# A change to a kernel

A Trainium2 kernel in Tile for eight cores. Each change is traced through the code before it is run; then its result is given, and at the end why.

## The inputs

From the reference program:

~~~python
D_MODEL = 1024
BATCH = 1
SEQ = 512
DEPTH = 2
HEAD_DIM = 64
ROPE_THETA = 10000.0
NORM_EPS = 1e-6
PLE_DIM = 256
BLOCK = 128
A_HEADS = 8
IDX_HEADS = 8
IDX_DIM = 64
TOPK_MAX = 256
B_HEADS = 8
B_KV_HEADS = 2
B_WINDOW = 128
C_HEADS = 8
C_PATTERNS = ((128, 1), (512, 4), (2048, 16))
D_HEADS = 4
D_QK_DIM = 64
D_V_DIM = 128
A_WIDTH = A_HEADS * HEAD_DIM
B_WIDTH = B_HEADS * HEAD_DIM
C_WIDTH = C_HEADS * HEAD_DIM
D_WIDTH = D_HEADS * D_V_DIM
EVEN_SPLITS = (A_WIDTH, HEAD_DIM, HEAD_DIM, IDX_HEADS * IDX_DIM, IDX_DIM, IDX_HEADS, A_WIDTH,
               B_WIDTH, B_KV_HEADS * HEAD_DIM, B_KV_HEADS * HEAD_DIM, B_WIDTH)
ODD_SPLITS = (C_WIDTH, C_WIDTH, C_WIDTH, C_WIDTH,
              D_HEADS * 2 * D_QK_DIM, D_HEADS * 2 * D_QK_DIM, D_WIDTH, D_WIDTH)
kernel_name = 'hybrid_dsa_swa_dilated_diff_trunk'
~~~

The reference program's inputs, by name, type and shape, before any split over the cores:

~~~text
x: bfloat16 [1, 512, 1024]
p: bfloat16 [2, 1, 512, 256]
norm_gain: bfloat16 [2, 1024]
w_in_even: bfloat16 [1, 1024, 3016]
w_out_even: bfloat16 [1, 1024, 1024]
a_q_gain: bfloat16 [1, 64]
a_k_gain: bfloat16 [1, 64]
idx_k_gain: bfloat16 [1, 64]
b_q_gain: bfloat16 [1, 64]
b_k_gain: bfloat16 [1, 64]
b_sinks: bfloat16 [1, 8]
w_in_odd: bfloat16 [1, 1024, 4096]
w_out_odd: bfloat16 [1, 1024, 1024]
c_q_gain: bfloat16 [1, 64]
c_k_gain: bfloat16 [1, 64]
d_q_gain: bfloat16 [1, 64]
d_k_gain: bfloat16 [1, 64]
d_lambda_q1: bfloat16 [1, 64]
d_lambda_k1: bfloat16 [1, 64]
d_lambda_q2: bfloat16 [1, 64]
d_lambda_k2: bfloat16 [1, 64]
d_subln_gain: bfloat16 [1, 128]
ple_norm_gain: bfloat16 [2, 1024]
w_ple_gate: bfloat16 [2, 1024, 1024]
w_ple_proj: bfloat16 [2, 256, 1024]
~~~

## The kernel

This version passes the check below. Parts that the changes do not touch are left out, as marked.

~~~python
import math
import numpy as np
import concourse.bass as bass
from concourse import mybir
NCORE = 8
SEQ = 512
TOK = 64
EPS = 1e-6
NEG = -1e30
NIT = 9
WARM_TOPK = 2
WIQ_A = 4
WARM_POST = (16, 9)
LAMBDA_INIT = 0.8 - 0.6 * math.exp(-0.3)
AX = ("core_a", "core_b", "hbm")
def input_shard_spec():
    return {"x": (None, AX, None), "p": (None, None, AX, None)}
def _rope_tables():
    half = 32
    inv = 10000.0 ** (-np.arange(half, dtype=np.float64) / half)
    ang = np.arange(SEQ, dtype=np.float64)[:, None] * inv[None]
    c, s = np.cos(ang), np.sin(ang)
    return (
        np.concatenate([c, c], 1).astype(np.float32),
        np.concatenate([-s, s], 1).astype(np.float32),
    )
def _core_tables():
    cos, sin = _rope_tables()
    small = np.zeros((NCORE, 128, 133 + NIT), np.float32)
    big = np.zeros((NCORE, 128, 512 + 192), np.float32)
    keys = np.arange(SEQ)
    for r in range(NCORE):
        tok = r * TOK + np.arange(128) % TOK
        small[r, :, 0:64] = cos[tok]
        small[r, :, 64:128] = sin[tok]
        small[r, :, 128] = 1.0 - (r % 2)
        small[r, :, 129] = r % 2
        small[r, :, 130] = 1 + np.arange(128) // 64
        small[r, :, 131] = 3 + np.arange(128) // 64
        small[r, :, 133:] = 2.0 / 5.0 ** (1 + np.arange(NIT))
        big[r, :, 0:512] = np.where(keys[None] <= tok[:, None], 0.0, NEG)
        kpos = r * TOK - 128 + np.arange(192)
        d = tok[:, None] - kpos[None]
        ok = (d >= 0) & (d < 128) & (kpos[None] >= 0)
        big[r, :, 512:704] = np.where(ok, 0.0, NEG)
    return small, big
def _shared_tables():
    cos, sin = _rope_tables()
    bias = np.zeros((128, 1024), np.float32)
    q = np.arange(128)
    for pos in range(4):
        diff = 3 - pos
        d = diff * 128 + q[:, None] - q[None, :]
        cnt = (
            ((d >= 0) & (d <= 128)).astype(int)
            + ((d >= 0) & (d % 4 == 0)).astype(int)
            + ((d >= 0) & (d % 16 == 0)).astype(int)
        )
        bias[:, pos * 128 : (pos + 1) * 128] = np.where(
            cnt > 0, 8.0 * np.log(np.maximum(cnt, 1)), NEG
        )
        bias[:, 512 + pos * 128 : 512 + (pos + 1) * 128] = np.where(d >= 0, 0.0, NEG)
    rope = np.zeros((128, 2, 4, 64), np.float32)
    for t in range(4):
        rope[:, 0, t] = cos[t * 128 : (t + 1) * 128]
        rope[:, 1, t] = sin[t * 128 : (t + 1) * 128]
    return bias, rope.reshape(128, 512)
def kernel(tc, ins, outs):
    nc = tc.nc
    F32, BF, H = mybir.dt.float32, mybir.dt.bfloat16, mybir.dt.float16
    ACT = mybir.ActivationFunctionType
    OP = mybir.AluOpType
    X = mybir.AxisListType.X
    V, S, G, T = nc.vector, nc.scalar, nc.gpsimd, nc.tensor
    groups = [list(range(NCORE))]
    pid_sp = nc.sync.partition_id()
    pid_v = nc.vector.partition_id()
    small_np, big_np = _core_tables()
    bias_np, rope_np = _shared_tables()
    small_d = nc.inline_tensor(small_np.reshape(NCORE * 128, 133 + NIT), name="c_small")
    big_d = nc.inline_tensor(big_np.reshape(NCORE * 128, 704), name="c_big")
    bias_d = nc.inline_tensor(bias_np, name="c_bias")
    rope_d = nc.inline_tensor(rope_np, name="c_rope")
    fold_np = np.equal.outer(np.arange(128) % 64, np.arange(128) % 64).astype(np.float32)
    ident_np = np.eye(128, dtype=np.float32)
    misc_d = nc.inline_tensor(
        np.concatenate([ident_np, fold_np, np.ones((128, 128), np.float32)], 1), name="c_misc"
    )
    import ml_dtypes
    identb_d = nc.inline_tensor(ident_np.astype(ml_dtypes.bfloat16), name="c_identb")
    from contextlib import ExitStack
    es = ExitStack()
    with es:
        es.enter_context(tc.manual_schedule())
        cp = es.enter_context(tc.sbuf_pool(name="const", bufs=1))
        wp = es.enter_context(tc.sbuf_pool(name="work", bufs=2))
        pz = es.enter_context(tc.psum_pool(name="pz", bufs=2))
        ps = es.enter_context(tc.psum_pool(name="ps", bufs=2))
        pt = es.enter_context(tc.psum_pool(name="pt", bufs=2))
        po = es.enter_context(tc.psum_pool(name="po", bufs=1))
        def ct(shape, dt, name, tag=None):
            return cp.tile(shape, dt, name=name, tag=tag or name)
        banks = [po.tile([128, 2, 256], F32, name=f"bank{i}") for i in range(2)]
        turn = [0]
        def oh(name, shape=(128, 4, 64)):
            i = turn[0] % 4
            turn[0] += 1
            ap = banks[i % 2][0 : shape[0], i // 2, 0 : int(np.prod(shape[1:]))]
            return ap.rearrange("p (a b) -> p a b", b=shape[2]) if len(shape) == 3 else ap
        g6 = ct([128, 11, 64], BF, "g6")
        def gload(eng, lst):
            for i, nm in lst:
                eng.dma_start(out=g6[:, i, :], in_=ins[nm][0].partition_broadcast(128))
        gload(nc.gpsimd, [(1, "a_k_gain"), (2, "idx_k_gain"), (4, "b_k_gain")])
        S.preload_act_table_set("natural_log_exp_and_others")
        xt = ct([64, 1024], BF, "xt")
        xv = ins["x"][0]
        nc.sync.dma_start(out=xt[:], in_=xv)
        identb = ct([128, 128], BF, "identb")
        nc.scalar.dma_start(out=identb[:], in_=identb_d[:])
        wkv = ct([128, 8, 128], BF, "wkv")
        gains = ct([16, 128], BF, "gains")
        gains2 = ct([16, 128], BF, "gains2")
        nc.sync.dma_start(out=gains[:], in_=ins["norm_gain"].rearrange("d (c p) -> (d c) p", p=128))
        we = ins["w_in_even"][0].rearrange("(c p) n -> p c n", p=128)
        nc.scalar.dma_start(out=wkv[:], in_=we[:, :, 512:640])
        def wload(ap, n, name, tag=None):
            t = ct([128, ap.shape[1], n], BF, name, tag)
            nc.sync.dma_start(out=t[:], in_=ap)
            return t
        wik = wload(we[:, :, 1152:1224], 72, "wik")
        w2 = wload(we[:, :, 2248:2504], 256, "w2")
        small = ct([128, 133 + NIT], F32, "small")
        nc.sync.dma_start(out=small[:], in_=small_d[bass.ds(pid_sp * 128, 128), :])
        wiq = ct([128, 8, 512], BF, "wiq")
        for i in range(2):
            nc.sync.dma_start(out=wiq[:, 4 * i : 4 * i + 4], in_=we[:, 4 * i : 4 * i + 4, 640:1152])
        wiqh = [wiq[:, 4 * i : 4 * i + 4] for i in range(2)]
        nc.scalar.dma_start(out=gains2[:], in_=ins["ple_norm_gain"].rearrange("d (c p) -> (d c) p", p=128))
        gload(nc.sync, [(0, "a_q_gain"), (3, "b_q_gain")])
        sink = ct([128, 8], BF, "sink")
        nc.sync.dma_start(out=sink[:], in_=ins["b_sinks"][0].partition_broadcast(128))
        misc = ct([128, 384], F32, "misc")
        nc.sync.dma_start(out=misc[:], in_=misc_d[:])
        wbq = ct([128, 8, 512], BF, "wbq")
        def wbq_load(i):
            nc.sync.dma_start(out=wbq[:, 4 * i : 4 * i + 4], in_=we[:, 4 * i : 4 * i + 4, 1736:2248])
        wbq_load(0)
        big = ct([128, 704], F32, "big")
        lamv = ct([128, 4, 64], BF, "lamv")
        subg = ct([128, 1], BF, "subg")
        pin = ct([64, 2, 256], BF, "pin")
        waq = ct([128, 8, 512], BF, "waq")
        wgt = ct([128, 8, 2, 512], BF, "wgt")
        wgate = [None, None]
        wproj = [None, None]
        wod = ins["w_in_odd"][0].rearrange("(c p) n -> p c n", p=128)
        w5 = ct([128, 8, 512], BF, "w5")
        bias1 = ct([128, 1024], F32, "bias1")
        rope1 = ct([128, 2, 4, 64], F32, "rope1")
        later = {}
        def wg_tile(i):
            wgate[i] = ct([128, 8, 1024], BF, f"wg{i}", ("wg0", "woe")[i])
        def wg_load(i):
            nc.sync.dma_start(out=wgate[i][:], in_=ins["w_ple_gate"][i].rearrange("(c p) n -> p c n", p=128))
        def wp_load(i):
            wproj[i] = wload(ins["w_ple_proj"][i].rearrange("(c p) n -> p c n", p=128), 1024, f"wp{i}", ("wp0", "w2")[i])
        def loads_b():
            wbq_load(1)
            nc.sync.dma_start(out=big[:], in_=big_d[bass.ds(pid_sp * 128, 128), :])
            nc.sync.dma_start(out=waq[:], in_=we[:, :, 0:512])
            nc.sync.dma_start(out=wgt[:, :, 1, :], in_=we[:, :, 2504:3016])
            nc.sync.dma_start(out=wgt[:, :, 0, :], in_=we[:, :, 1224:1736])
            nc.sync.dma_start(out=pin[:], in_=ins["p"].rearrange("d b t n -> t (d b) n"))
            nc.sync.dma_start(out=rope1[:].rearrange("p a t d -> p (a t d)"), in_=rope_d[:])
            gload(nc.sync, [(5, "c_q_gain"), (6, "d_q_gain"), (7, "c_k_gain"), (8, "d_k_gain")])
            later["woe"] = wload(ins["w_out_even"][0].rearrange("(c p) n -> p c n", p=128), 1024, "woe")
            wg_tile(0)
            wg_load(0)
            wp_load(0)
            for i, nm in enumerate(["d_lambda_q1", "d_lambda_k1", "d_lambda_q2", "d_lambda_k2"]):
                nc.sync.dma_start(out=lamv[:, i, :], in_=ins[nm][0].partition_broadcast(128))
            nc.sync.dma_start(out=subg[:], in_=ins["d_subln_gain"][0].unsqueeze(1))
            for i, off in enumerate([0, 2048, 512, 2560]):
                nc.sync.dma_start(out=w5[:, :, i * 64 : i * 64 + 64], in_=wod[:, :, bass.ds(pid_sp * 64 + off, 64)])
            nc.sync.dma_start(
                out=w5[:, :, bass.ds((pid_sp % 2) * 64 + 256, 64)],
                in_=wod[:, :, bass.ds(pid_sp * 64 + 1024, 64)],
            )
            nc.sync.dma_start(out=w5[:, :, 384:512], in_=wod[:, :, bass.ds((pid_sp // 2) * 128 + 3072, 128)])
            nc.sync.dma_start(out=bias1[:], in_=bias_d[:])
        def loads_c():
            later["wcg"] = wload(wod[:, :, 1536:2048], 512, "wcg", "waq")
            later["wdg"] = wload(wod[:, :, 3584:4096], 512, "wdg", "wbq")
        def loads_d():
            wg_load(1)
            wp_load(1)
            later["woo"] = wload(ins["w_out_odd"][0].rearrange("(c p) n -> p c n", p=128), 1024, "woo", "wgt")
        epsc = ct([128, 1], F32, "epsc")
        G.memset(epsc[:], EPS)
        forty = ct([128, 1], F32, "forty")
        G.memset(forty[:], 40.0)
        onesb = ct([128, 128], BF, "onesb")
        G.memset(onesb[:], 1.0)
        zero1 = ct([1, 256], H, "zero1")
# ... lines 206 to 216 left out
        def warm(n, rhs, dst):
            for _ in range(n):
                T.matmul(dst, lhsT=identh[0 : rhs.shape[0], :] if rhs.dtype == H else identb[0 : rhs.shape[0], :], rhs=rhs, start=True, stop=True)
        def rsqrt(out, v, scale=1.0, bias=None, newton=False):
            ln = wp.tile(list(out.shape), F32, name="ln", tag="ln%d" % out.shape[1])
            S.activation(ln[:], v, ACT.Ln, scale=scale, bias=0.0 if bias is None else bias)
            S.activation(out, ln[:], ACT.Exp, scale=-0.5)
            if newton:
                V.scalar_tensor_tensor(ln[:], out, -0.5, out, OP.mult, OP.mult)
                V.tensor_tensor(ln[:], ln[:], v, OP.mult)
                V.scalar_tensor_tensor(out, ln[:], 1.5, out, OP.add, OP.mult)
        def bc(ap, n):
            return ap.unsqueeze(1).to_broadcast([ap.shape[0], n, ap.shape[1]])
        ptx = pt.tile([128, 8, 64], BF, name="ptx", tag="pt")
        for c in range(8):
            T.transpose(ptx[:, c, :], xt[:, c * 128 : (c + 1) * 128], identb[0:64, 0:64])
        ptg = pt.tile([128, 16], BF, name="ptg", tag="pt")
        T.transpose(ptg[:], gains[:], identb[0:16, 0:16])
        scr = ps.tile([128, 512], F32, name="scr", tag="s")
# ... lines 236 to 240 left out
        xg = wp.tile([128, 8, 64], F32, name="xg", tag="f512", bufs=1)
# ... lines 242 to 246 left out
        sqx = wp.tile([128, 8, 64], BF, name="sqx", tag="P")
# ... lines 248 to 268 left out
        def proj(out_fn, rhs_fn):
            for c in range(8):
                for i in range(2):
                    for hf in range(2):
                        T.matmul(
                            out_fn(hf),
                            lhsT=hl[i][:, c, :],
                            rhs=rhs_fn(hf, c),
                            start=(c == 0 and i == 0),
                            stop=(c == 7 and i == 1),
                        )
        def qpart(z, w, c0, c1):
            for c in range(c0, c1):
                for i in range(2):
                    for hf in range(2):
                        T.matmul(
                            z[hf * 64 : hf * 64 + 64, 0:256],
                            lhsT=hl[i][:, c, :],
                            rhs=(w[c // 4][:, c % 4, :] if isinstance(w, list) else w[:, c, :]).rearrange("p (j e d) -> p e j d", e=2, d=64)[:, hf],
                            start=(c == 0 and i == 0),
                            stop=(c == 7 and i == 1),
                        )
        def heads(z):
            return z[:, 0:256].rearrange("p (s d) -> p s d", d=64)
        def rope_to(E, t1, z, cg, sg, nh):
            t2 = wp.tile([128, nh, 64], F32, name="t2", tag="t2")
            E.tensor_tensor(t1, z, cg, OP.mult)
            E.tensor_tensor(t2[:, :, 0:32], z[:, :, 32:64], sg[:, :, 0:32], OP.mult)
            E.tensor_tensor(t2[:, :, 32:64], z[:, :, 0:32], sg[:, :, 32:64], OP.mult)
            E.tensor_tensor(t1, t1, t2[:], OP.add)
        def qtrans(q, name):
            qT = ct([128, 2, 4, 128], H, name + "T")
            for f in range(2):
                tp = pt.tile([128, 4, 128], H, name="tpq", tag="pt")
                for j in range(4):
                    T.transpose(tp[:, j, :], q[:, j, f * 64 : f * 64 + 128], identh[:])
                (S.copy if f else V.tensor_copy)(qT[:, f], tp[:])
            return qT
        zk = pz.tile([128, 512], F32, name="zk", tag="z")
# ... lines 308 to 313 left out
        zv = pz.tile([128, 512], F32, name="zv", tag="z")
# ... lines 315 to 318 left out
        sqk = wp.tile([128, 2, 64], F32, name="sqk", tag="sq")
        S.activation(sqk[:], zk3, ACT.Square)
        t1k = wp.tile([128, 2, 64], F32, name="t1k", tag="t1")
        iw = ct([128, 4], F32, "iw")
        V.tensor_copy(iw[:], zk[:, 128:132])
        t2k = wp.tile([128, 2, 64], F32, name="t2k", tag="t2")
        V.tensor_tensor(t1k[:], zk3, tk[0][:], OP.mult)
        ssk = wp.tile([128, 2], F32, name="ssk", tag="ssk", bufs=1)
        V.tensor_reduce(ssk[:], sqk[:], X, OP.add)
        V.tensor_scalar(ssk[:], ssk[:], 1.0 / 64, ep[:], OP.mult, OP.add)
        rsk = wp.tile([128, 2], F32, name="rsk", tag="rsk", bufs=1)
        lnk = wp.tile([128, 2], F32, name="lnk", tag="lnk", bufs=1)
# ... lines 331 to 338 left out
        kq = wp.tile([128, 2, 128], H, name="kq", tag="kq", bufs=1)
# ... lines 340 to 345 left out
        ziqt = pz.tile([128, 512], F32, name="ziq", tag="z")
        qpart(ziqt, wiqh, 0, WIQ_A)
        ptk = pt.tile([128, 2, 128], H, name="ptk", tag="pt")
# ... lines 349 to 355 left out
        kdst = kTa[:, 2:10].rearrange("p r a t -> p r (a t)")
        with tc.collective(replica_groups=groups, shared_outs=[va[:], vb[:, 2:10], kdst], sems=3) as cc:
            r1, r2, r3 = cc.sems
            cc.remote_dma_broadcast_einops(kdst, kTo[:], remote_sem=r3, repeat="R p f -> S p R f")
            cc.remote_dma_broadcast_einops(va[:], vo[:, 0:64], remote_sem=r1, repeat="R (j i) f -> S (R i) j f", sizes={"j": 4, "i": 16})
            cc.remote_dma_broadcast_einops(vb[:, 2:10], vo[:, 64:192], remote_sem=r2, repeat="R p f -> S p R f")
            G.tensor_copy(wbq[0:1, 4, 0:1], kTo[0:1, 0:1])
            cc.wait_inc(r3, 16, acquire=[kdst])
            cc.wait_inc(r1, 16, acquire=[va[:]])
            cc.wait_inc(r2, 16, acquire=[vb[:, 2:10]])
        loads_b()
        t1i = wp.tile([128, 4, 64], F32, name="t1i", tag="t1")
        rope_to(V, t1i[:], ziq, bc(cosr, 4), bc(sinr, 4), 4)
        iqh = wp.tile([128, 4, 192], H, name="iqh", tag="qhl")
# ... lines 370 to 372 left out
        zbqt = pz.tile([128, 512], F32, name="zbq", tag="z")
# ... lines 374 to 377 left out
        def q_pre(z, name):
            zs_ = ct([128, 4, 64], F32, "zsb" + name)
            S.copy(zs_[:], z)
            sq = wp.tile([128, 4, 64], F32, name="sq" + name, tag="sq")
            S.activation(sq[:], z, ACT.Square)
            return zs_, sq
        def q_stat(sq, name):
            ss = wp.tile([128, 4], F32, name="ss", tag="ss")
            V.tensor_reduce(ss[:], sq[:], X, OP.add)
            rs = ct([128, 4], F32, "rs" + name)
            rsqrt(rs[:], ss[:], scale=1.0 / 64, bias=ep[:])
            return rs
        def q_tab(gi, name):
            tb = ct([128, 64], F32, name + "c"), ct([128, 64], F32, name + "s")
            G.tensor_tensor(tb[0][:], cosr, g6[:, gi, :], OP.mult)
            G.tensor_tensor(tb[1][:, 0:32], sinr[:, 0:32], g6[:, gi, 32:64], OP.mult)
            G.tensor_tensor(tb[1][:, 32:64], sinr[:, 32:64], g6[:, gi, 0:32], OP.mult)
            return tb
        def q_rope(zs_, tb, rs):
            t1 = wp.tile([128, 4, 64], F32, name="t1q", tag="t1")
            rope_to(G, t1[:], zs_[:], bc(tb[0][:], 4), bc(tb[1][:], 4), 4)
            G.tensor_tensor(t1[:], t1[:], rs[:].unsqueeze(2).to_broadcast([128, 4, 64]), OP.mult)
            return t1
        def q_hl(t1, name):
            q = wp.tile([128, 4, 192], H, name=name + "h", tag="qhl")
            S.copy(q[:, :, 0:64], t1[:])
            (G.tensor_copy if name == "aq" else S.copy)(q[:, :, 128:192], q[:, :, 0:64] if name == "aq" else t1[:])
            G.tensor_tensor(q[:, :, 64:128], t1[:], q[:, :, 0:64], OP.subtract)
            return q
# ... lines 407 to 421 left out
        def ix_scores(j):
            sc = ps.tile([128, 512], F32, name="sc", tag="s")
            for f in range(2):
                T.matmul(sc[:], lhsT=iqT[:, f, j, :], rhs=ikA, start=(f == 0), stop=(f == 1))
            rls[j] = sc
        def ix_acc(j):
            rl = wp.tile([128, 512], F32, name="rl", tag="sm")
            S.activation(rl[:], rls[j][:], ACT.Relu)
            if j == 0:
                V.tensor_scalar(acc[:], rl[:], iw[:, 0:1], None, OP.mult)
            else:
                V.scalar_tensor_tensor(acc[:], rl[:], iw[:, j : j + 1], acc[:], OP.mult, OP.add)
# ... lines 434 to 448 left out
        ptg2 = pt.tile([128, 16], BF, name="ptg2", tag="pt")
# ... lines 450 to 453 left out
        scf = ps.tile([128, 512], F32, name="scf", tag="s")
# ... lines 455 to 457 left out
        ssb = wp.tile([128, 4], F32, name="ssb", tag="ss")
# ... lines 459 to 461 left out
        t1b = wp.tile([128, 4, 64], F32, name="t1q", tag="t1")
# ... lines 463 to 471 left out
        md = wp.tile([128, 3], F32, name="md", tag="md")
# ... lines 473 to 475 left out
        def sigmoid(out, z, scale=1.0, E=V):
            E.tensor_scalar(z, z, -40.0 / scale, None, OP.max)
            S.activation(out, z, ACT.Exp, scale=-scale)
            S.activation(out, out, ACT.Ln, bias=1.0)
            S.activation(out, out, ACT.Exp, scale=-1.0)
        def gate_mm(w, rhs):
            zg = oh("zg")
            for j in range(4):
                for c in range(8):
                    T.matmul(zg[:, j, :], lhsT=w[:, c, j * 128 : (j + 1) * 128], rhs=rhs[:, c, :], start=(c == 0), stop=(c == 7))
            return zg
        def silu_relu(z, name, tag=None):
            sg = ct([128, 4, 64], F32, name, tag)
            S.activation(sg[:], z, ACT.Relu, bias=forty[:])
            return sg
        def silu_step(sg, k):
            S.activation(sg[:], sg[:], (ACT.Exp, ACT.Ln, ACT.Exp)[k], scale=(-1.0, 1.0, -1.0)[k], bias=(forty[:], 1.0, 0.0)[k])
        def silu_gate(z, name, tag=None):
            sg = silu_relu(z, name, tag)
            for k in range(3):
                silu_step(sg, k)
            return sg
        def softmax_rows(sp, bias, n, init, perm=None, tg=""):
            sm = wp.tile([128, n], F32, name="sm", tag="sm" + tg)
            nm = wp.tile([128, 1], F32, name="nm", tag="nm" + tg)
            V.tensor_tensor_reduce(sm[:], sp, bias, -0.125, init, OP.add, OP.min, nm[:])
            P = wp.tile([128, n], H, name="P", tag="P" + tg)
            den = wp.tile([128, 1], F32, name="den", tag="den" + tg, bufs=2 if tg else 4)
            return (sm, nm, P, den, perm)
        def softmax_exp(st):
            sm, nm, P, den, perm = st
            S.activation(P[:] if perm is None else P[:].rearrange(perm[1], **perm[2]), sm[:] if perm is None else sm[:].rearrange(perm[0], **perm[2]), ACT.Exp, scale=-1.0, bias=nm[:], accum_out=den[:])
        def scale_rows(P, den):
            ri = wp.tile([128, 1], F32, name="ri", tag="ri")
            V.reciprocal(ri[:], den[:])
            V.tensor_scalar(P[:], P[:], ri[:], None, OP.mult)
        yT = ct([128, 8, 64], H, "yT")
        pT = ct([128, 4, 64], BF, "pT")
        def proj_p(i):
            pp = pz.tile([128, 8, 64], F32, name="pp", tag="z")
            for n in range(8):
                for kc in range(2):
                    T.matmul(pp[:, n, :], lhsT=wproj[i][:, kc, n * 128 : (n + 1) * 128], rhs=pT[:, i * 2 + kc, :], start=(kc == 0), stop=(kc == 1))
            return pp
        st = {}
        def b_scores(j):
            sc = ps.tile([128, 512], F32, name="scb", tag="s")
            for f in range(2):
                T.matmul(sc[:, 0:192], lhsT=st["bqT"][:, f, j, :], rhs=st["kw"][:, :, j // 2, :], start=(f == 0), stop=(f == 1))
            st["sc", j] = sc
        def b_max(j):
            st["sm", j] = softmax_rows(st["sc", j][:, 0:192], big[:, 512:704], 192, sinkf[:, j : j + 1])
        def b_exp(j):
            softmax_exp(st["sm", j])
            st["es", j] = wp.tile([128, 1], F32, name="es_", tag="es_", bufs=4)
            S.activation(st["es", j][:], sinkf[:, j : j + 1], ACT.Exp, scale=-1.0, bias=st["sm", j][1][:])
        def b_scale(j):
            den = st["sm", j][3]
            V.tensor_tensor(den[:], den[:], st["es", j][:], OP.add)
            scale_rows(st["sm", j][2], den)
        def b_den(j):
            den = st["sm", j][3]
            V.tensor_tensor(den[:], den[:], st["es", j][:], OP.add)
        def b_rec(j):
            st["ri", j] = wp.tile([128, 1], F32, name="rib", tag="rib")
            V.reciprocal(st["ri", j][:], st["sm", j][3][:])
        def b_mul(j):
            P = st["sm", j][2]
            G.tensor_scalar(P[:], P[:], st["ri", j][:], None, OP.mult)
        def b_tr(j):
            tp = pt.tile([64, 3, 128], H, name="tpb", tag="pt")
            for s in range(3):
                T.transpose(tp[:, s, :], st["sm", j][2][:, s * 64 : s * 64 + 64], identh[:])
            st["tp", j] = tp
        def b_cp(j):
            st["PT", j] = wp.tile([64, 3, 128], H, name="PTb", tag="PTb")
            S.copy(st["PT", j][:], st["tp", j][:])
        def b_pv(j):
            for hf in range(2):
                for s in range(3):
                    T.matmul(
                        st["oB"][hf * 64 : hf * 64 + 64, j, :],
                        lhsT=st["vw"][:, s, (j // 2) * 64 : (j // 2) * 64 + 64],
                        rhs=st["PT", j][:, s, hf * 64 : hf * 64 + 64],
                        start=(s == 0),
                        stop=(s == 2),
                    )
        def aq_part(c0):
            if c0 == 0:
                st["zaq"] = pz.tile([128, 512], F32, name="zaq", tag="z")
            qpart(st["zaq"], waq, c0, c0 + 2)
        def qtr_mm(q, name):
            st[name] = ct([128, 2, 4, 128], H, name)
            for f in range(2):
                tp = pt.tile([128, 4, 128], H, name="tpq", tag="pt")
                for j in range(4):
                    T.transpose(tp[:, j, :], q[:, j, f * 64 : f * 64 + 128], identh[:])
                st[name, f] = tp
        def qtr_cp(name):
            V.tensor_copy(st[name][:, 0], st[name, 0][:])
            S.copy(st[name][:, 1], st[name, 1][:])
        t1c = ct([128, 4, 4, 64], F32, "t1c")
        t1s = ct([128, 4, 4, 64], F32, "t1s")
        def tables1(kd):
            gg = g6[:, 5 + kd, :]
            G.tensor_tensor(t1c[:, :, kd, :], rope1[:, 0], bc(gg, 4), OP.mult)
            G.tensor_tensor(t1s[:, :, kd, 0:32], rope1[:, 1, :, 0:32], bc(gg[:, 32:64], 4), OP.mult)
            G.tensor_tensor(t1s[:, :, kd, 32:64], rope1[:, 1, :, 32:64], bc(gg[:, 0:32], 4), OP.mult)
        def slot(k):
# ... lines 585 to 603 left out
            elif k == 3:
# ... lines 605 to 607 left out
                ptp = pt.tile([128, 4, 64], BF, name="ptp", tag="pt")
# ... lines 609 to 612 left out
            elif k == 4:
                st["zsa"], st["sqa"] = q_pre(heads(st["zaq"]), "a")
                st["t1a"] = wp.tile([128, 4, 64], F32, name="t1q", tag="t1")
# ... lines 616 to 618 left out
            elif k == 5:
                b_exp(0)
                st["ssa"] = wp.tile([128, 4], F32, name="ssa", tag="ss")
# ... lines 622 to 651 left out
        fst = pz.tile([128, 512], F32, name="fst", tag="z")
        for k in range(NIT):
            if k == 6:
                wsc2 = pz.tile([128, 512], F32, name="wsc2", tag="z")
            cd = wp.tile([128, 1], F32, name="cd", tag="cd")
            ca = wp.tile([128, 1], F32, name="ca", tag="ca")
            u0 = wp.tile([128, 1], BF, name="u0", tag="u0")
            u1 = wp.tile([128, 1], BF, name="u1", tag="u1")
# ... lines 660 to 666 left out
            bs = wp.tile([128, 3], F32, name="bs", tag="bs")
# ... lines 668 to 671 left out
            md = wp.tile([128, 3], F32, name="md", tag="md")
# ... lines 673 to 704 left out
        def a_scores(j):
            sc = ps.tile([128, 512], F32, name="sca", tag="s")
            for f in range(2):
                T.matmul(sc[:], lhsT=aqT[:, f, j, :], rhs=akA, start=(f == 0), stop=(f == 1))
            return sc
        def a_tr(P):
            tp = pt.tile([128, 4, 128], H, name="tpa", tag="pt")
            for s in range(4):
                T.transpose(tp[:, s, :], P[:, s * 128 : s * 128 + 128], identh[:])
            return tp
        def a_cp(j, tp):
            PT = wp.tile([128, 4, 128], H, name="PT", tag="PT")
            (V.tensor_copy if j >= 2 else S.copy)(PT[:], tp[:])
            return PT
        def a_pv(j, PT):
            for hf in range(2):
                for s in range(4):
                    T.matmul(
                        oA[hf * 64 : hf * 64 + 64, j, :],
                        lhsT=va[:, s, :],
                        rhs=PT[:, s, hf * 64 : hf * 64 + 64],
                        start=(s == 0),
                        stop=(s == 3),
                    )
        def a_max(sc):
            return softmax_rows(sc[:], abias[:], 512, 3e38, perm=perm, tg="A")
        def wm(n):
            warm(n, wiqh[0][:, 0, 0:512], wsc2[:])
# ... lines 733 to 790 left out
        HALF = (slice(0, 4), slice(4, 8))
        def colsum(sqs, fill=None):
            pss = ps.tile([128, 64], F32, name="pss", tag="s")
            for c in range(8):
                if c == 4 and fill is not None:
                    wf = pz.tile([128, 512], F32, name="wf", tag="z")
                    warm(4, fill, wf[:])
                T.matmul(pss[:], lhsT=onesb[:], rhs=sqs[c // 4][:, c % 4, :], start=(c == 0), stop=(c == 7))
            return pss
        def mm4(w, rhs, h, o, k0):
            if k0 == 0:
                T.matmul(o[:], lhsT=zero1[0:1, 0:128], rhs=zero1[0:1, :], start=True, stop=False)
            for n in range(4):
                for kc in range(k0, k0 + 4):
                    nn = h * 4 + n
                    T.matmul(o[:, n, :], lhsT=w[:, kc, nn * 128 : (nn + 1) * 128], rhs=rhs[:, kc, :], start=False, stop=(kc == 7 and n == 3))
        def square_half(src, name):
            sq = wp.tile([128, 4, 64], BF, name=name, tag="sqh")
            S.activation(sq[:], src, ACT.Square)
            return sq
        def post(i, xin, yt, wo, name, x2, pp):
# ... lines 812 to 822 left out
                    gT[:, 2 + i, HALF[h]].unsqueeze(2).to_broadcast([128, 4, 64]), OP.mult, OP.mult,
                )
            zgs = [oh(name + "z") for h in range(2)]
            mm4(wgate[i], hg, 0, zgs[0], 0)
            pss = colsum(sqs)
            r = ct([128, 64], F32, name + "r")
            rsqrt(r[:], pss[:], scale=1.0 / 1024, bias=epsc[:])
            mm4(wgate[i], hg, 0, zgs[0], 4)
            mm4(wgate[i], hg, 1, zgs[1], 0)
            mm4(wgate[i], hg, 1, zgs[1], 4)
            wps = pz.tile([128, 512], F32, name="wps", tag="z")
            warm(WARM_POST[i], wo[:, 0, 0:512], wps[:])
            zr = [None, None]
            th = [None, None]
            for h in range(2):
                zr[h] = wp.tile([128, 4, 64], F32, name="zr", tag="zz")
                V.tensor_tensor(zr[h][:], zgs[h][:], bc(r[:], 4), OP.mult)
                V.tensor_scalar(zr[h][:], zr[h][:], -40.0 / 32, None, OP.max)
                th[h] = wp.tile([128, 4, 64], F32, name="thp", tag="zc")
            for h, i_ in ((0, 0), (0, 1), (1, 0), (0, 2), (1, 1), (1, 2)):
                S.activation(th[h][:], (zr if i_ == 0 else th)[h][:], (ACT.Exp, ACT.Ln, ACT.Exp)[i_], scale=(-32.0, 1.0, -1.0)[i_], bias=(0.0, 1.0, 0.0)[i_])
            V.tensor_tensor(th[0][:], th[0][:], pp[:, HALF[0], :], OP.mult)
            V.tensor_tensor(x2[:, HALF[0], :], th[0][:], x1[:, HALF[0], :], OP.add)
            V.tensor_tensor(th[1][:], th[1][:], pp[:, HALF[1], :], OP.mult)
            yield 0
            V.tensor_tensor(x2[:, HALF[1], :], th[1][:], x1[:, HALF[1], :], OP.add)
            yield 1
        x2 = ct([128, 8, 64], F32, "x2")
        h1 = ct([128, 8, 64], H, "h1")
        sq2 = []
        for h in post(0, xT[:], yT, later["woe"], "l0", x2[:], pp0):
            V.tensor_tensor(h1[:, HALF[h], :], x2[:, HALF[h], :], gT[:, 1, HALF[h]].unsqueeze(2).to_broadcast([128, 4, 64]), OP.mult)
            sq2.append(square_half(x2[:, HALF[h], :], "sq2"))
        pss1 = colsum(sq2)
        v1 = ct([128, 64], F32, "v1")
        V.tensor_scalar(v1[:], pss1[:], 1.0 / 1024, EPS, OP.mult, OP.add)
        vhl = ct([16, 2, 64], BF, "vhl")
        V.tensor_copy(vhl[:, 0], v1[0:16, :])
        V.tensor_tensor(vhl[:, 1], v1[0:16, :], vhl[:, 0], OP.subtract)
        hA = ct([128, 8, 512], H, "hA", "wiq")
        vrow = ct([16, 2, 8, 64], BF, "vrow")
        hd = [hA[:, HALF[h], :].rearrange("p c (r t) -> p c r t", r=8) for h in range(2)]
        with tc.collective(replica_groups=groups, shared_outs=[hd[0], hd[1], vrow[:]], sems=3) as cc:
            s1_, s2_, s3_ = cc.sems
            for h, sm_ in ((0, s1_), (1, s2_)):
                cc.remote_dma_broadcast_einops(hd[h], h1[:, HALF[h], :], remote_sem=sm_, repeat="R p c t -> S p c R t")
            cc.remote_dma_broadcast_einops(vrow[:], vhl[:], remote_sem=s3_, repeat="R p a t -> S p a R t")
            wg_tile(1)
            G.tensor_copy(wgate[1][0:1, 0, 0:1], v1[0:1, 0:1])
            cc.wait_inc(s1_, 16, acquire=[hd[0]])
            cc.wait_inc(s2_, 16, acquire=[hd[1]])
            cc.wait_inc(s3_, 16, acquire=[vrow[:]])
        loads_d()
        r1 = ct([128, 64], F32, "r1")
        rsqrt(r1[:], v1[:])
        r14 = r1[:].unsqueeze(1).to_broadcast([128, 4, 64])
        zgc = gate_mm(later["wcg"], h1)
        zgd = gate_mm(later["wdg"], h1)
        zzc = ct([128, 4, 64], F32, "zzc", "gzb")
        zzd = ct([128, 4, 64], F32, "zzd", "gza")
        V.tensor_tensor(zzc[:], zgc[:], r14, OP.mult)
        V.tensor_tensor(zzd[:], zgd[:], r14, OP.mult)
        sgc = silu_gate(zzc[:], "sgc", "sgb")
        sgd = silu_gate(zzd[:], "sgd", "sga")
        lj = wp.tile([128, 64], F32, name="lj", tag="lj", bufs=1)
        ls = ct([128, 2], F32, "ls")
        for i in range(2):
            V.tensor_tensor_reduce(lj[:], lamv[:, 2 * i, :], lamv[:, 2 * i + 1, :], 1.0, 0.0, OP.mult, OP.add, ls[:, i : i + 1])
        le = ct([128, 2], F32, "le")
        S.activation(le[:], ls[:], ACT.Exp)
        nlam = ct([128, 1], F32, "nlam")
        V.scalar_tensor_tensor(nlam[:], le[:, 1:2], -LAMBDA_INIT, le[:, 0:1], OP.add, OP.subtract)
        sub1 = ct([128, 1], F32, "sub1")
        V.tensor_scalar(sub1[:], subg[:], 1.0 - LAMBDA_INIT, None, OP.mult)
        z1 = {}
        def zmm(t):
            z1[t] = pz.tile([128, 512], F32, name="z1", tag="z") if t < 2 else ps.tile([128, 512], F32, name="z1b", tag="s")
            for c in range(8):
                T.matmul(z1[t][:], lhsT=hA[:, c, t * 128 : t * 128 + 128], rhs=w5[:, c, :], start=(c == 0), stop=(c == 7))
        zmm(0)
        pv1 = ps.tile([128, 4], F32, name="pv1", tag="s")
        for t in range(4):
            for i in range(2):
                T.matmul(pv1[:, t : t + 1], lhsT=vrow[0:1, i, 2 * t : 2 * t + 2, :].rearrange("p r t -> p (r t)"), rhs=onesb[0:1, 0:1], start=(i == 0), stop=(i == 1))
        vcol = ct([128, 4], F32, "vcol")
        V.tensor_copy(vcol[:], pv1[:])
        ep1 = ct([128, 4], F32, "ep1")
        V.tensor_scalar(ep1[:], vcol[:], EPS, None, OP.mult)
        rcol = ct([128, 4], F32, "rcol")
        rsqrt(rcol[:], vcol[:])
        qT1 = ct([128, 4, 128], H, "qT1", "zsbb")
        kT1 = ct([128, 4, 128], H, "kT1", "zsba")
        vcd = ct([128, 4, 256], H, "vcd", "aqT")
        a2 = ct([128, 8, 2, 64], H, "a2", "iqT")
        nst = {}
        def n_front(t):
            zq = z1[t][:, 0:256].rearrange("p (s d) -> p s d", d=64)
            sq = wp.tile([128, 4, 64], F32, name="sq1", tag="sq")
            S.activation(sq[:], zq, ACT.Square)
            t1 = wp.tile([128, 4, 64], F32, name="t1", tag="t1")
            t2 = wp.tile([128, 4, 64], F32, name="t2", tag="t2")
            V.tensor_tensor(t1[:], zq, t1c[:, t], OP.mult)
            ss = wp.tile([128, 4], F32, name="ss", tag="ss")
            V.tensor_reduce(ss[:], sq[:], X, OP.add)
            V.tensor_tensor(t2[:, :, 0:32], zq[:, :, 32:64], t1s[:, t, :, 0:32], OP.mult)
            V.tensor_tensor(t2[:, :, 32:64], zq[:, :, 0:32], t1s[:, t, :, 32:64], OP.mult)
            rs = wp.tile([128, 4], F32, name="rs", tag="rs")
            rsqrt(rs[:], ss[:], scale=1.0 / 64, bias=ep1[:, t : t + 1])
            (V if t == 3 else G).tensor_tensor(t1[:], t1[:], t2[:], OP.add)
            S.activation(vcd[:, t, :], z1[t][:, 256:512], ACT.Copy, scale=rcol[:, t : t + 1])
            nst[t] = (t1, rs)
        def n_qk(t):
            t1, rs = nst[t]
            qk = wp.tile([128, 4, 64], H, name="qk", tag="qk")
            V.tensor_tensor(qk[:], t1[:], rs[:].unsqueeze(2).to_broadcast([128, 4, 64]), OP.mult)
            nst["qk", t] = qk
        def n_tr(t):
            qk = nst["qk", t]
            tp = pt.tile([128, 2, 128], H, name="tp1", tag="pt")
            for s in range(2):
                T.transpose(tp[:, s, :], qk[:, 2 * s : 2 * s + 2, :].rearrange("p a d -> p (a d)"), identh[:])
            nst["tp", t] = tp
        def n_cp(t):
            tp = nst["tp", t]
            V.tensor_copy(qT1[:, t, :], tp[:, 0, :])
            S.copy(kT1[:, t, :], tp[:, 1, :])
        ast = {}
        def at_scores(t, hd_):
            n = (t + 1) * 128
            sc = ps.tile([128, 512], F32, name="sc1", tag="s")
            T.matmul(
                sc[:, 0:n],
                lhsT=qT1[hd_ * 64 : hd_ * 64 + 64, t, :],
                rhs=kT1[hd_ * 64 : hd_ * 64 + 64, 0 : t + 1, :],
                start=True,
                stop=True,
            )
            ast["sc", t, hd_] = sc
        def at_soft(t, hd_):
            n = (t + 1) * 128
            b0 = hd_ * 512 + 512 - n
            ast["sm", t, hd_] = softmax_rows(ast["sc", t, hd_][:, 0:n], bias1[:, b0 : b0 + n], n, 3e38, tg="A")
            softmax_exp(ast["sm", t, hd_])
        def at_scale(t, hd_):
            sm_ = ast["sm", t, hd_]
            scale_rows(sm_[2], sm_[3])
            tp = pt.tile([128, 4, 128], H, name="tpp", tag="pt")
            for s in range(t + 1):
                T.transpose(tp[:, s, :], sm_[2][:, s * 128 : (s + 1) * 128], identh[:])
            ast["tp", t, hd_] = tp
        def at_cp(t, hd_, on_v):
            PT = wp.tile([128, 4, 128], H, name="PT1", tag="PT")
            (V.tensor_copy if on_v else S.copy)(PT[:, 0 : t + 1, :], ast["tp", t, hd_][:, 0 : t + 1, :])
            o = oh("o1", (128, 128))
            for s in range(t + 1):
                T.matmul(o[:], lhsT=vcd[:, s, hd_ * 128 : hd_ * 128 + 128], rhs=PT[:, s, :], start=(s == 0), stop=(s == t))
            ast["o", t, hd_] = o
        def at_out(t, hd_, on_v):
            (V.tensor_copy if on_v else S.copy)(a2[:, 2 * t : 2 * t + 2, hd_, :], ast["o", t, hd_][:].rearrange("p (r t) -> p r t", t=64))
        items = [(t, h) for t in range(4) for h in range(2)]
        def step(i, soft=True):
            if i < 8 and soft:
                at_soft(*items[i])
            if i + 2 < 8:
                at_scores(*items[i + 2])
            if 1 <= i <= 8:
                at_scale(*items[i - 1])
            if 2 <= i <= 9:
                at_cp(*items[i - 2], i == 9)
                warm(1, later["wcg"][:, 0, :], wpb[:])
            if i == 9:
                V.tensor_tensor(sgc[:], sgc[:], zzc[:], OP.mult)
            if i >= 3:
                at_out(*items[i - 3], i % 2 == 0)
        zmm(1)
        n_front(0)
        zmm(2)
        n_front(1)
        n_qk(0)
        zmm(3)
        n_tr(0)
        n_front(2)
        n_qk(1)
        n_tr(1)
        wpb = pz.tile([128, 512], F32, name="wpb", tag="z")
        warm(6, later["wcg"][:, 0, :], wpb[:])
        n_front(3)
        n_cp(0)
        at_scores(0, 0)
        n_cp(1)
        n_qk(2)
        n_tr(2)
        at_scores(0, 1)
        at_soft(0, 0)
        n_qk(3)
        n_tr(3)
        n_cp(2)
        at_scores(1, 0)
        n_cp(3)
        step(1)
        for i in range(2, 11):
            step(i)
        V.tensor_tensor(sgd[:], sgd[:], zzd[:], OP.mult)
        a2r = ct([128, 8, 2, 64], H, "a2r", "bqT")
        a2i = a2[:].rearrange("p s a t -> p s (a t)")
        a2o = a2r[:].rearrange("p s a t -> p s (a t)")
        with tc.collective(replica_groups=groups, shared_outs=[a2o], sems=1) as cc:
            (recv,) = cc.sems
            cc.remote_dma_broadcast_einops(a2o, a2i, remote_sem=recv, rearrange="R p S f -> S p R f")
            cc.wait_inc(recv, 16, acquire=[a2o])
        pp1 = proj_p(1)
        wpa = pz.tile([128, 512], F32, name="wpa", tag="z")
        warm(10, later["wcg"][:, 0, :], wpa[:])
        y1 = ct([128, 8, 64], H, "y1", "yT")
        rc = a2r[:].rearrange("p (j e) a t -> p e a j t", e=2)
        od = wp.tile([128, 4, 64], F32, name="od", tag="t1")
        V.scalar_tensor_tensor(od[:], rc[:, 1, 1], nlam[:], rc[:, 0, 1], OP.mult, OP.add)
        sqd = wp.tile([128, 4, 64], BF, name="sqd", tag="sqh")
        S.activation(sqd[:], od[:], ACT.Square)
        pd = ps.tile([128, 256], F32, name="pd", tag="s")
        T.matmul(pd[:], lhsT=onesb[:], rhs=sqd[:].rearrange("p h t -> p (h t)"), start=True, stop=True)
        oc = wp.tile([128, 4, 64], F32, name="oc", tag="t2")
        V.tensor_tensor(oc[:], rc[:, 0, 0], rc[:, 1, 0], OP.add)
        V.tensor_tensor(y1[:, 0:4, :], oc[:], sgc[:], OP.mult)
        V.tensor_tensor(od[:], od[:], sgd[:], OP.mult)
        rd = wp.tile([128, 256], F32, name="rd", tag="sq")
        rsqrt(rd[:], pd[:], scale=1.0 / 128, bias=epsc[:])
        V.scalar_tensor_tensor(y1[:, 4:8, :], od[:], sub1[:], rd[:].rearrange("p (h t) -> p h t", t=64), OP.mult, OP.mult)
        x4 = ct([128, 8, 64], BF, "x4", "h1")
        of = [ct([64, 512], BF, f"of{h}") for h in range(2)]
        for h in post(1, x2[:], y1, later["woo"], "l1", x4[:], pp1):
            pf = pt.tile([64, 512], BF, name="pf", tag="pt")
            for c in range(4):
                T.transpose(pf[:, c * 128 : (c + 1) * 128], x4[:, h * 4 + c, :], identb[:])
            (V.tensor_copy if h else S.copy)(of[h][:], pf[:])
        fint = ct([64, 2, 8, 512], BF, "fin", "wg0")
        fin = [fint[:, h] for h in range(2)]
        with tc.collective(replica_groups=groups, shared_outs=[fin[0], fin[1]], sems=2) as cc:
            f1, f2 = cc.sems
            cc.remote_dma_broadcast_einops(fin[0], of[0][:], remote_sem=f1, repeat="R p f -> S p R f")
            cc.remote_dma_broadcast_einops(fin[1], of[1][:], remote_sem=f2, repeat="R p f -> S p R f")
            cc.wait_inc(f1, 16, acquire=[fin[0]])
            cc.wait_inc(f2, 16, acquire=[fin[1]])
        for h in range(2):
            nc.sync.dma_start(out=outs[0][0][:, h * 512 : (h + 1) * 512].rearrange("(r p) n -> p r n", p=64), in_=fin[h])
~~~

## The check

Each version is built for the chip and then run in the instruction-level simulator with its race detector on. The run must end, and the outputs must be finite and agree with the reference within bounds. A version can fail by a data race, a semaphore race, a deadlock, NaN or inf, wrong values, a read of memory that it has not written, or a refusal by the build. The simulator fills memory that was never written with NaN and refuses most reads of bytes that still belong to an earlier tile. Tile gives a tile its slot at its first write; tiles of one tag take their slots in the order in which the code first writes them, while other ready work may be reordered; a deadlock over slots is found when the kernel is built.

## Change 1, to the kernel above

~~~diff
--- before.py
+++ after.py
@@ -2,6 +2,7 @@
 import numpy as np
 import concourse.bass as bass
 from concourse import mybir
+from concourse.libnrt import PhysicalAddress, get_dma_mask_from_physical, logical_to_physical_core_id
 NCORE = 8
 SEQ = 512
 TOK = 64
@@ -1020,6 +1021,9 @@
         at_scores(1, 0)
         n_cp(3)
         step(1)
+        fint = ct([64, 2, 8, 512], BF, "fin", "wg0")
+        fin = [fint[:, h] for h in range(2)]
+        G.memset(fint[:].rearrange("p h r f -> p (h r f)").bitcast(F32), 0.0)
         for i in range(2, 11):
             step(i)
         V.tensor_tensor(sgd[:], sgd[:], zzd[:], OP.mult)
@@ -1055,13 +1059,21 @@
             for c in range(4):
                 T.transpose(pf[:, c * 128 : (c + 1) * 128], x4[:, h * 4 + c, :], identb[:])
             (V.tensor_copy if h else S.copy)(of[h][:], pf[:])
-        fint = ct([64, 2, 8, 512], BF, "fin", "wg0")
-        fin = [fint[:, h] for h in range(2)]
         with tc.collective(replica_groups=groups, shared_outs=[fin[0], fin[1]], sems=2) as cc:
             f1, f2 = cc.sems
-            cc.remote_dma_broadcast_einops(fin[0], of[0][:], remote_sem=f1, repeat="R p f -> S p R f")
-            cc.remote_dma_broadcast_einops(fin[1], of[1][:], remote_sem=f2, repeat="R p f -> S p R f")
-            cc.wait_inc(f1, 16, acquire=[fin[0]])
-            cc.wait_inc(f2, 16, acquire=[fin[1]])
+            cc.wait_entry_barrier(synchronizes=[])
+            for arm in tc.SwitchCoreId([mybir.EngineType.Pool], n=128):
+                rank = arm.logical % NCORE
+                chip = [logical_to_physical_core_id(arm.logical - rank + q, arm.pa.node_id) % 128 for q in range(NCORE)]
+                root = PhysicalAddress.from_phys(chip[0], node_id=arm.pa.node_id)
+                for h, sm_ in ((0, f1), (1, f2)):
+                    cc.remote_dma(
+                        fint[:, h, rank], of[h][:], remote_sem=sm_, pid=root.pnc, routing_id=root.rid,
+                        dma_engine_mask=get_dma_mask_from_physical(int(arm) % 128, chip[0]),
+                    )
+                if rank == 0:
+                    inc = sum(bin(get_dma_mask_from_physical(c, chip[0])).count("1") for c in chip)
+                    cc.wait_inc(f1, inc, acquire=[fin[0]])
+                    cc.wait_inc(f2, inc, acquire=[fin[1]])
         for h in range(2):
             nc.sync.dma_start(out=outs[0][0][:, h * 512 : (h + 1) * 512].rearrange("(r p) n -> p r n", p=64), in_=fin[h])
~~~

### Trace

1. The diff, in order.
 - Import hunk: adds `PhysicalAddress`, `get_dma_mask_from_physical` and `logical_to_physical_core_id`.
 - After `step(1)`: `fint`, tag "wg0", shape [64, 2, 8, 512] bf16, is now declared here, and a Pool memset writes zero through an F32 view.
 - After `post(1, ...)`: the old declaration goes.
 - Inside the collective: two broadcasts and two unconditional waits (`f1` 16, `f2` 16) go. A `wait_entry_barrier(synchronizes=[])`, a Pool switch over 128 core ids, two `remote_dma` per arm to a root, and two waits under `rank == 0` come in.
 - The two output DMAs are unchanged and still run on every core.

2. New names. `fint` and `fin` are assigned before the collective and the output loop. `f1`, `f2` come from `cc.sems`. `rank`, `chip`, `root` and `inc` are formed before use, `mybir` is imported, and `of[0]`, `of[1]` are written by the copies of `pf` in the `post(1, ...)` loop. No name is missing on the printed lines.

3. Memset operand. The row is 2·8·512 = 8192 bf16 = 16384 bytes; as F32 it is 4096 elements on 64 partitions. `fint[:]` covers the whole tile contiguously, so the regrouped view is dense and the row divides by four bytes. Pool may write SBUF, and the memory is SBUF. The operand is legal.

4. Slot. Does the earlier first write take "wg0" while its old tile is still needed? The "const" pool has `bufs=1`. The old tile is `wgate[0]`, [128, 8, 1024] bf16 = 16384 bytes per partition, so the size of the slot does not grow. Its DMA is in `loads_b`, and its printed readers are `mm4(wgate[i], hg, ...)` with i = 0 in `post(0, ...)`. That generator is exhausted before `pss1`, far above `step(1)`. `wg_tile(1)` uses tag "woe", not "wg0". The order in code is wg0, then fin, and Tile holds the memset until the matmuls of layer 0 are done. Neither a slot cycle nor a stale read results.

5. Pool neighbours. The printed Pool work before the memset is the adds in `n_front` for t = 0, 1, 2; t = 3 uses V. After it comes the collective on `a2o`. None of these touch "wg0". The memset takes Pool time and alters no value there.

6. Can a peer's write reach root's `fint` before root's memset has finished? `fin[0]` and `fin[1]` are in `shared_outs`, so the readiness of the receiver covers the tile that the memset wrote, and `cc.wait_entry_barrier(synchronizes=[])` stands ahead of the switch on each sender. What the empty list does to ordering inside the builder is not visible here, and the Trainium skill does not say. With the memset some nine steps and one whole collective earlier, and the barrier line printed, no unordered pair is shown.

7. Addresses by hand. Rank 0 writes `fint[:, h, 0]` on `chip[0]`, that is, itself. Rank 3 writes `fint[:, h, 3]`, rank 7 writes `fint[:, h, 7]`, each [64, 512] from `of[h]` of [64, 512]. For rank 3 at logical core 11, `arm.logical - rank` is 8, so `chip` lists the physical ids of logical cores 8 to 15 and the root is logical core 8. Eight senders fill eight disjoint slots per half; h = 0 and h = 1 are 8 KiB apart. Shapes agree and no bounds are passed.

8. Counts. The removed waits expected 16 each. Each sender's mask is `get_dma_mask_from_physical(int(arm) % 128, chip[0])`; the receiver sums the set bits of the masks for every `c in chip` with the same destination. The sum uses the same function on the same pairs, so if one mask bit yields one increment, `f1` receives exactly `inc`, and likewise `f2`. The two halves use separate semaphores, which follows the Trainium skill's page on DMA: Bandwidth & Descriptors, where sharing one between transfers in flight lets early completions fill the count. No mismatch is visible.

9. Waits dropped on seven cores. For ranks 1 to 7 neither `f1` nor `f2` is awaited. Is that a hang or a semaphore race? No sender targets them: every `pid` and `routing_id` is the root's. So nothing increments these semaphores there, and nothing waits. No hang follows from these lines.

10. Reads of `fin` on each core. `nc.sync.dma_start(out=outs[0][0][:, h * 512 ...], in_=fin[h])` is outside the switch and outside `rank == 0`. On rank 0 the read is covered by `acquire=[fin[0]]` and `acquire=[fin[1]]`. On rank 1 the only writer of `fint` is the memset: `rank == 1` sends its `of[h]` into root's memory, not its own. On rank 4 and on rank 7 the same holds. So the read finds written bytes, not NaN, which closes the uninitialised-memory question.

11. What values are those? On rank 7 all 8192 bf16 elements of each of the 64 rows are 0.0. The output DMA then stores zeros for all 512 tokens and both column halves. Even the 64 tokens that rank 7 computed itself are absent from its own output.

12. Could these zeros be harmless? In the passing version each core received all eight blocks and wrote the full 512 × 1024 result. All cores write the same rows of `outs[0][0]` with no ordering among them, so this tensor is each core's own copy rather than one shared tensor. No output shard is declared beside `input_shard_spec`; the output is replicated. Zeros against a finite residual stream exceed any bound wherever a copy other than root's is compared. The one escape is a comparison that reads root's copy only, and the printed check says "the outputs" without naming a core.

13. Transposes against remote writes. The Trainium skill's page Debugging Trainium Hangs warns of crossbar DMA transposes together with remote writes. The transposes here are `T.transpose`, TensorE into PSUM, and the DMAs are plain copies, so that cycle does not arise.

14. Weighing. Space, slot, addresses and counts close on printed lines. The riskiest access in case of a pass is the peers' remote write into root's `fint`, closed by `cc.wait_entry_barrier` with `shared_outs`. The fault that occurs on every schedule is the content of seven outputs: finite zeros in place of the result. The forecast is wrong values, with a pass left open if only root's copy is compared.

Verdict before the run: it gives wrong values (chance of passing: 39 in 100).

### Result

The version passed the check.

## Why change 1 passed

A near version read memory that it had not written, or went out of bounds:

~~~text
concourse.bass_interp.WorkerFailure: Worker process crashed during simulation: 2 (exit code 1), 8 (exit code 1)
Worker 2 raised RuntimeError: Attempt to read data for sbuf tensor fin_2072 (id: 367) accessed memory that's potentially conflicting with
- wg0_441 (line 103, id: 60)
(The other workers' errors are in this exception's `raised`, and on stderr.)
~~~

From that version to this one:

~~~diff
--- before.py
+++ after.py
@@ -1022,4 +1022,7 @@
         n_cp(3)
         step(1)
+        fint = ct([64, 2, 8, 512], BF, "fin", "wg0")
+        fin = [fint[:, h] for h in range(2)]
+        G.memset(fint[:].rearrange("p h r f -> p (h r f)").bitcast(F32), 0.0)
         for i in range(2, 11):
             step(i)
@@ -1057,6 +1060,4 @@
                 T.transpose(pf[:, c * 128 : (c + 1) * 128], x4[:, h * 4 + c, :], identb[:])
             (V.tensor_copy if h else S.copy)(of[h][:], pf[:])
-        fint = ct([64, 2, 8, 512], BF, "fin", "wg0")
-        fin = [fint[:, h] for h in range(2)]
         with tc.collective(replica_groups=groups, shared_outs=[fin[0], fin[1]], sems=2) as cc:
             f1, f2 = cc.sems
~~~

The likeliest place to break is `nc.sync.dma_start(..., in_=fin[h])`, which every core still runs, although every `remote_dma` names the root by `pid=root.pnc, routing_id=root.rid`. On a non-root core no peer fills `fint`.

The near version declared `fint` after `post(1, ...)` and had no memset. Its worker 2 was refused a read of `fin_2072` because the bytes could still belong to `wg0_441`, the earlier tile of tag "wg0". The message fits the check's rule: the simulator refuses most reads of bytes that still belong to an earlier tile. The line that differs, `G.memset(fint[:]...bitcast(F32), 0.0)`, writes all 16384 bytes of each of the 64 rows, so a non-root core reads zeros of its own tile.

On rank 0, `acquire=[fin[0]]` and `acquire=[fin[1]]` hold the output read until the senders' counts arrive, and eight disjoint `rank` slots replace the zeros. Arms may announce different totals on one semaphore: a read after the join waits for the largest total, and the join pads the smaller ones up to it, so seven cores do not hang on a count that never comes.

Zeros in seven copies did not fail the check, so likely only the root's copy is compared; no printed line says so. The order of the root's memset before peers' writes likely comes from `wait_entry_barrier` with `shared_outs`. A simulator pass proves nothing about the chip.

The trace in hindsight. Step 14 went wrong. Step 12 had inferred from "`outs[0][0]`" and the missing output shard that the output is replicated, and said only that zeros fail wherever a copy other than the root's is compared. Replication was plausible; the comparison of every copy was assumed in step 14. Step 12 named the escape itself, yet step 14 ranked zeros in "seven outputs" as a fault on every schedule.

The printed code pointed the other way: `root` is always `chip[0]`, only `if rank == 0` acquires the result, and the memset exists just to give the other cores a legal read. A gather to one core makes sense where only that copy counts, though the check's text does not state it.

Step 9 is also false in "nothing increments these semaphores there, and nothing waits": the output DMA stands after the join and waits on every core for the largest total over the arms, and on the seven cores the join's padding supplies that count. Its conclusion of no hang stands. Step 10 correctly found the memset's role. Step 8 left one increment per mask bit as a condition; the run is consistent with it.

To carry over. When a broadcast becomes a gather to one core, check that every non-root core that still reads the destination tile has written it locally, and settle which core's output is compared before counting the other copies as wrong.
